# A change to a kernel

A Trainium2 kernel in raw Bass. Each change is traced through the code before it is run; then its result is given, and at the end why.

## The inputs

From the reference program:

~~~python
D_MODEL = 1024
BATCH = 1
SEQ = 512
DEPTH = 1
DEC_BATCH = 8
DEC_SEQ = 1
PAST_LEN = 512
PAGE_SIZE = 128
D_MIX = D_MODEL
H_A = 6
DK_A = 64
DV_A = 64
CHUNK_A = 64
H_B = 6
DK_B = 32
DV_B = 64
H_C = 4
DH_C = 64
DILATED_PAIRS = ((128, 1), (512, 4), (2048, 16))
QB_C = 128
QB_B = 128
N_GROUPS = 4
EXPERTS_PER_GROUP = 4
N_EXPERTS = N_GROUPS * EXPERTS_PER_GROUP
TOP_K_IN_GROUP = 2
D_FF_E = 512
PLE_DIM = 256
RMS_EPS = 1e-6
MASK_VALUE = -1e30
COL_SIZES = (H_A * DK_A, H_A * DK_A, H_A * DV_A, H_A * DV_A,
             H_B * 2 * DK_B, H_B * 2 * DK_B, H_B * DV_B,
             H_C * DH_C, H_C * DH_C, H_C * DH_C,
             H_C * DH_C, H_C * DH_C, H_C * DH_C,
             H_C * DH_C, H_C * DH_C, H_C * DH_C)
N_IN = 2 * H_A * DK_A + 2 * H_A * DV_A + 2 * H_B * 2 * DK_B + H_B * DV_B + 3 * len(DILATED_PAIRS) * H_C * DH_C
kernel_name = 'hybrid_hgrn2_diffattn_dilated_hmoe_step'
~~~

The reference program's inputs, by name, type and shape:

~~~text
x_prompt: float32 [1, 512, 1024]
x_sample: float32 [8, 1, 1024]
state_hgrn: float32 [1, 8, 6, 64, 64]
cache_k_diff: float32 [1, 40, 128, 6, 2, 32]
cache_v_diff: float32 [1, 40, 128, 6, 64]
cache_win128: float32 [1, 8, 128, 2, 4, 64]
cache_win512: float32 [1, 8, 512, 2, 4, 64]
cache_win2048: float32 [1, 8, 512, 2, 4, 64]
page_table: int32 [8, 4]
p_prompt: float32 [1, 1, 512, 256]
p_sample: float32 [1, 8, 1, 256]
norm_mix: float32 [1, 1024]
w_in: float32 [1, 1024, 4992]
hgrn_lb_logits: float32 [1, 384]
hgrn_norm: float32 [1, 64]
diff_lambda: float32 [1, 4, 32]
diff_norm: float32 [1, 64]
w_out: float32 [1, 1024, 1024]
norm_ffn: float32 [1, 1024]
router_group_w: float32 [1, 1024, 4]
router_group_b: float32 [1, 4]
router_expert_w: float32 [1, 1024, 16]
router_expert_b: float32 [1, 16]
moe_w_gate: float32 [1, 16, 1024, 512]
moe_w_up: float32 [1, 16, 1024, 512]
moe_w_down: float32 [1, 16, 512, 1024]
norm_ple: float32 [1, 1024]
ple_w_gate: float32 [1, 1024, 1024]
ple_w_proj: float32 [1, 256, 1024]
norm_final: float32 [1024]
~~~

## The kernel

This version passes the check below. Parts that the changes do not touch are left out, as marked.

~~~python
import numpy as np
import concourse.bass as bass
from concourse import mybir
from contextlib import ExitStack
F32 = mybir.dt.float32
BF16 = mybir.dt.bfloat16
I32 = mybir.dt.int32
U8 = mybir.dt.uint8
ALU = mybir.AluOpType
ACT = mybir.ActivationFunctionType
AX = mybir.AxisListType
P = 128
D = 1024
DC = D // P
SEQ = 512
NT = SEQ // P
NS = 8
NTOK = SEQ + NS
N_IN = 4992
SLAB = 384
# ... lines 21 to 24 left out
HA = HB = 6
HC = 4
# ... lines 27 to 39 left out
CAPW = FF * DC * 2 + D * FC
# ... lines 41 to 51 left out
PART = 2
PE_STEPS = ("lev_mm", "kt", "h_out", "h_state", "dst_v", "dst_o")
# ... lines 54 to 61 stand in the diff
        col = s * SLAB
        if s < 7:
            kinds = ("FM", "FM", "TM", "TM", "FM", "FM", "TM")[s]
            if kinds == "FM":
                units += [("FM", s, c * P, P, (s, c)) for c in range(3)]
            else:
                units += [("TM", s, 0, SLAB, (s, i)) for i in range(NT)]
        else:
            g, half = divmod(col - C_COL, 768)
            if half == 0:
                units += [("FM", s, c * P, P, (7 + g, c)) for c in range(3)]
            else:
                units += [("FM", s, 0, P, (7 + g, 3))]
                units += [("TM", s, P, 2 * P, (7 + g, i)) for i in range(NT)]
        units.append(("SM", s, 0, SLAB, None))
        units[-1], units[-2] = units[-2], units[-1]
    out = []
    for n, un in enumerate(units):
        out.append(un)
        if n and units[n - 1][0] == "SM":
            out.append(("SS", units[n - 1][1], 0, SLAB, None))
    if out[-1][0] == "SM":
        out.append(("SS", out[-1][1], 0, SLAB, None))
    return out
def unit_marks(units):
    last = {sl: max(u for u in range(len(units)) if units[u][1] == sl and units[u][0] != "SS") for sl in range(NSLAB)}
    summed = {units[u][1]: u for u in range(len(units)) if units[u][0] == "SS"}
    return last, summed
# ... lines 90 to 95 left out
def schedule(units):
    last, summed = unit_marks(units)
    steps, todo = [], [(u, c, c + PART) for u, un in enumerate(units) for c in ((0,) if un[0] == "SS" else range(0, DC, PART))]
    def project_one():
        u, c0, c1 = todo.pop(0)
        steps.append(("proj", u, c0, c1))
        at = ORDER.index(units[u][1])
        if u == last[units[u][1]] and c1 == DC and at + 2 < NSLAB:
            steps.append(("slab", at + 2))
            if at < 8:
                steps.extend([("copy", 1 + x, at) for x in range(2)])
            elif at < 10:
                steps.extend([("copy", 0, 4 * (at - 8) + x) for x in range(4)])
    def project(upto):
        while todo and todo[0][0] <= upto:
            project_one()
    def weave(seq, share):
        owed = 0
# ... lines 114 to 122 left out
    steps.append(("samp_t",))
    project(last[1] + 2)
    steps.append(("act_fn",))
    project(last[1] + 4)
    steps.append(("log_f",))
    project(max(last[2], summed[2]))
    steps.append(("state_in",))
# ... lines 130 to 132 left out
    h.append(("lev_d", 0))
    for i in range(NT):
        h += [("io_a", i), ("lev_mm", i, 0), ("io_b", i)]
        for l in range(1, LEVELS + 1):
            j = i * LEVELS + l - 1
            if j + 1 < nlev:
                h.append(("lev_d", j + 1))
            h += [("lev_q", j), ("lev_cp", i, l - 1), ("lev_mm", i, l)]
            if l == 3:
                h.append(("kt", i))
# ... lines 143 to 145 left out
    steps.append(("state_out",))
    project(last[6])
    nd = NT * HB
    d = []
    for n in range(nd + 2):
        if n < nd:
            d.append(("d_s", n))
        if 1 <= n <= nd:
            d.append(("d_t", n - 1))
        if n >= 2:
            d.append(("d_pv", n - 2))
    c = []
    nc_ = 4 * NT
    for n in range(nc_ + 2):
        if n < nc_:
            c.append(("c_s", n))
        if 1 <= n <= nc_:
# ... lines 163 to 177 stand in the diff
            at_q = k + Q_LAG
            steps += [("q_out",), ("cached", 0, 0), ("cached", 1, 0)]
        if at_q is not None and keys and k >= at_q:
            b = keys[0][1]
# ... lines 182 to 215 stand in the diff
        def sb(name, shape, dt=F32):
# ... lines 217 to 222 left out
        EXPERT = sb("EXPERT", [P, 2 * CAPW])
        slab = [EXPERT[:, k * DC * SLAB:(k + 1) * DC * SLAB].rearrange("p (c n) -> p c n", c=DC) for k in range(2)]
        at0 = 2 * DC * SLAB
        cF = EXPERT[:, at0:at0 + 12 * SEQ].rearrange("p (g q t) -> p g q t", g=NG, q=4)
        at0 += 12 * SEQ
        iT = EXPERT[:, at0:at0 + NT * SLAB].rearrange("p (i n) -> p i n", i=NT)
        at0 += NT * SLAB
        gT = EXPERT[:, at0:at0 + (NT + 1) * SLAB].rearrange("p (i n) -> p i n", i=NT + 1)
        at0 += (NT + 1) * SLAB
        bvT = EXPERT[:, at0:at0 + NT * SLAB].rearrange("p (i n) -> p i n", i=NT)
        at0 += NT * SLAB
        cvT = EXPERT[:, at0:at0 + NT * NG * 256].rearrange("p (g i n) -> p g i n", g=NG, i=NT)
        at0 += NT * NG * 256
        stS = EXPERT[:, at0:at0 + NS * SLAB // 2].rearrange("p (b c v) -> p b c v", b=NS, c=3)
        at0 += NS * SLAB // 2
        kdil = [EXPERT[:, at0 + k * NG * 256:at0 + (k + 1) * NG * 256].rearrange("p (g n) -> p g n", g=NG)
                for k in range(2)]
        at0 += 2 * NG * 256
        S = EXPERT[:, at0:at0 + SLAB].rearrange("p (c n) -> p c n", c=3)
        at0 += SLAB
        blk = EXPERT[:, at0:at0 + P]
        at0 += P
        Sadd = EXPERT[:, at0:at0 + SLAB].rearrange("p (c n) -> p c n", c=3)
        at0 += SLAB
        xS = EXPERT[:, at0:at0 + DC * 32].rearrange("p (c t) -> p c t", c=DC)
# ... lines 248 to 250 left out
        XM = sb("XM", [P, NT + 1, D])
# ... lines 252 to 256 left out
        dF_ = sb("dF", [P, 6 * SEQ])
        dF = dF_[:].rearrange("p (a c t) -> p a c t", a=2, c=3)
        rw = sb("rw", [P, DC, 20])
        rbias = sb("rbias", [P, 20])
        wk = sb("wk", [P, 2, 3 * SEQ])
        work, work2 = wk[:, 0], wk[:, 1]
        PT = sb("PT", [P, 2, SEQ])
# ... lines 264 to 276 left out
        ps = ctx.enter_context(nc.psum_tensor("ps", [P, 8, 512], F32))
# ... lines 278 to 290 left out
        one_col = small[:, 400:416]
        sel4 = small[:, 184:192]
# ... lines 293 to 299 stand in the diff
        k0 = 2 * PAGES * SLAB
        st0 = 2 * DC * SLAB + 12 * SEQ + 2 * NT * SLAB + (NT + 1) * SLAB + NT * NG * 256
        qrep = [aF_[:, k0:k0 + NQ], EXPERT[:, st0:st0 + NQ]]
        SC = aF_[:, k0 + NQ:k0 + NQ + 96].rearrange("p (g r) -> p g r", g=NG)
        SD = EXPERT[:, 2 * DC * SLAB + 12 * SEQ + 1152:2 * DC * SLAB + 12 * SEQ + 1536].rearrange("p (j r) -> p j r", j=PAGES)
# ... lines 305 to 307 left out
        assert k0 + PAST + 1 + NDIL + NG <= 9 * NTOK - 2 * SLAB
# ... lines 309 to 314 stand in the diff
        hms = ds[0:96, 0:12]
        mB = ds[0:96, 16:24]
# ... lines 317 to 331 left out
        names = """act_seq dve_seq pool_seq cload nload consts rstd_ok xn_ok xt_pe xt_ok gain_pe gain_ok unit_pe unit_ok outs
# ... lines 333 to 335 left out
            kr_pe kr_ok  stload kused bq_ok q_st dec_row pv_pe pv_ok dec_pe row_ok
            ot_pe dec_done vb_pe kv_ok s_new s_o_pe s_o_ok
            ro_sq ro_e ro_ok mt_pe mt_ok woload woload_last wo_pe hres_ok n2_e u_ok u_st ut_pe ut_ok rl_pe  rt_e gexp
# ... lines 339 to 341 left out
        S_ = {n: sem(n) for n in names}
        xload = [sem(f"xload{i}") for i in range(NT + 1)]
        slabload = [sem(f"slabload{k}") for k in range(2)]
        kr_out = [sem(f"kr_out{k}") for k in range(2)]
# ... lines 346 to 350 left out
        W = [EXPERT[:, k * CAPW:(k + 1) * CAPW] for k in range(2)]
        wg_ = [w[:, 0:DC * FF].rearrange("p (c n) -> p c n", c=DC) for w in W]
        wu_ = [w[:, DC * FF:2 * DC * FF].rearrange("p (c n) -> p c n", c=DC) for w in W]
        wd_ = [w[:, 2 * DC * FF:].rearrange("p (c n) -> p c n", c=FC) for w in W]
        WO_LATE = (8 * D, 10 * D)
        wout_ = [EXPERT[:, x:x + D] for x in [c * D for c in range(6)] + list(WO_LATE)]
        aflat = aF_[:]
        dflat = dF_[:]
        wflat = wk[:].rearrange("p a n -> p (a n)")
        xg = [aflat[:, k * D:(k + 1) * D] for k in range(2)]
        xgT = [aflat[:, (2 + k) * D:(3 + k) * D].rearrange("p (c t) -> p c t", c=DC) for k in range(2)]
        hb = [dflat[:, k * FF:(k + 1) * FF] for k in range(2)]
        hT = [dflat[:, (2 + k) * FF:(3 + k) * FF].rearrange("p (c t) -> p c t", c=FC) for k in range(2)]
        yb_ = [wflat[:, k * D:(k + 1) * D] for k in range(2)]
        Ub = [wflat[:, k * D:(k + 1) * D] for k in range(3)]
        RT = [aflat[:, k * D:(k + 1) * D].rearrange("p (c t) -> p c t", c=DC) for k in range(4)]
        u2d = dram("u2d", [NTOK, D])
        q_d = dram("q_d", [NS, NQ])
        Yd = dram("Yd", [MAXT * P, D])
# ... lines 370 to 404 left out
        ple_ = EXPERT[:, 0:DC * D].rearrange("p (c n) -> p c n", c=DC)
        nfin = EXPERT[:, DC * D:(DC + 1) * D]
        q0 = CAPW
        hnT = [EXPERT[:, q0 + k * D:q0 + (k + 1) * D].rearrange("p (c t) -> p c t", c=DC) for k in range(2)]
        q0 += 2 * D
        sig = [EXPERT[:, q0 + k * D:q0 + (k + 1) * D] for k in range(2)]
        z0 = CAPW + 2 * DC * FF
        plp_ = EXPERT[:, z0:z0 + PC * D].rearrange("p (c n) -> p c n", c=PC)
        z0 += PC * D
        prow = [EXPERT[:, z0 + k * PLE:z0 + (k + 1) * PLE] for k in range(T5)]
        z0 += T5 * PLE
        pTt = [EXPERT[:, z0 + k * PLE:z0 + (k + 1) * PLE].rearrange("p (c t) -> p c t", c=PC) for k in range(2)]
        assert z0 + 2 * PLE <= at0 - DC * 32
        xflat = xT[:].rearrange("p c t -> p (c t)")
        pproj = [xflat[:, k * D:(k + 1) * D] for k in range(NT)] + [samp_[:, N_IN - D:N_IN]]
        assert off[0] <= N_IN - D
        PTf = PT[:].rearrange("p a n -> p (a n)")
        ybuf = [[aflat[:, k * D:(k + 1) * D] for k in range(2)], [aflat[:, (2 + k) * D:(3 + k) * D] for k in range(2)]]
        UNITS = projection_units()
        NU = len(UNITS)
        LASTU, SUMU = unit_marks(UNITS)
# ... lines 426 to 428 left out
        PART0_LAST = max(SUMU[sl] for sl in range(NSLAB) if sl not in LATER)
# ... lines 430 to 432 left out
        CW = 256 + 2 * HC
        assert NT * CW <= DC * NTOK - NS * SLAB
        resid = xflat0[:, 0:NT * CW].rearrange("p (r n) -> p r n", r=NT)
        res_d = dram("res_d", [SEQ, CW])
# ... lines 437 to 441 left out
        MT_BANK = [2, 4, 2, 4, 0]
# ... lines 443 to 448 stand in the diff
        def f2(ap, n):
# ... lines 450 to 453 left out
        def _(sp):
# ... lines 455 to 463 left out
            def load_slab(at):
                if at >= 2:
                    sp.wait_ge(S_["unit_pe"], 1 + LASTU[ORDER[at - 2]])
# ... lines 467 to 487 left out
            def q_out():
                sp.wait_ge(S_["unit_ok"], SUMU[11] + 1)
# ... lines 490 to 496 left out
            def cached(b, kv):
# ... lines 498 to 500 left out
                elif kv == 1 and b < 2:
                    sp.wait_ge(S_["kused"], NS - 1 + b)
                elif kv == 1:
# ... lines 504 to 515 left out
                if kv == 0:
                    sp.dma_start(qrep[buf], q_d[b:b + 1, :].to_broadcast([P, NQ])).then_inc(ld, 16)
            def outputs():
                sp.wait_ge(S_["unit_ok"], NU)
                wo = a["w_out"][0].rearrange("(c p) n -> p c n", p=P)
                sp.dma_start(EXPERT[:, 0:6 * D].rearrange("p (c n) -> p c n", c=6), wo[:, 0:6]).then_inc(S_["woload"], 16)
                out(o["k_diff_sample"].rearrange("l b t h m d -> (l b t) (h m d)"), samp[:, 5 * SLAB:6 * SLAB])
                out(o["v_diff_sample"].rearrange("l b t h d -> (l b t) (h d)"), samp[:, 6 * SLAB:7 * SLAB])
                for g in range(NG):
                    c = C_COL + g * 768 + 256
                    out(o["win_sample"][g][0, :, WIN[g] - 1].rearrange("b k h d -> b (k h d)"), samp[:, c:c + 512])
                for i in range(NT):
                    out(o["v_diff_prompt"][0, 0, i * P:(i + 1) * P].rearrange("t h d -> t (h d)"), bvT[:, i])
                    for g in range(NG):
                        lo = i * P - (SEQ - WIN[g])
                        if lo >= 0:
                            rows_ = (o["win_prompt"][g][0, 0, lo:lo + P, 1].rearrange("t h d -> t (h d)") if g == 0 else
                                     o["win_prompt"][g][0, 0, :, 1].rearrange("(s r) h d -> r s (h d)", r=4)[i])
                            out(rows_, cvT[:, g, i])
            does = dict(slab=load_slab, copy=copy, state_in=state_in, state_out=state_out, q_out=q_out, cached=cached,
                        outputs=outputs)
            for step, *arg in STEPS:
                if step in does:
                    does[step](*arg)
# ... lines 540 to 546 stand in the diff
                src = a["x_prompt"][0, i * P:(i + 1) * P, :] if i < NT else a["x_sample"].rearrange("b t d -> (b t) d")
                sp.wait_ge(S_["mt_pe"], i + 1)
                sp.dma_start(XM[0:tile_rows(i), i, :], src).then_inc(xload[i], 16)
            sp.wait_ge(S_["outs"], 16 * n_out)
            wsrc = dict(wg=a["moe_w_gate"][0].rearrange("e (c p) n -> p (e c) n", p=P),
                        wu=a["moe_w_up"][0].rearrange("e (c p) n -> p (e c) n", p=P),
                        wd=a["moe_w_down"][0].rearrange("e (c p) n -> p (e c) n", p=P))
            nch = dict(wg=DC, wu=DC, wd=FC)
            wdst = dict(wg=wg_, wu=wu_, wd=wd_)
            sp.wait_ge(S_["ro_ok"], NT + 1)
            sp.dma_start(plp_, a["ple_w_proj"][0].rearrange("(c p) n -> p c n", p=P)).then_inc(S_["pload"], 16)
# ... lines 558 to 563 stand in the diff
                sp.wait_ge(S_["u_ok"], i + 1)
                sp.dma_start(u2d[i * P:i * P + tile_rows(i), :], Ub[i % 3][0:tile_rows(i), :]).then_inc(S_["u_st"], 16)
# ... lines 566 to 583 left out
            sp.dma_start(nfin, a["norm_final"].rearrange("(o n) -> o n", o=1).to_broadcast([P, D])).then_inc(S_["pleload"], 16)
# ... lines 585 to 590 left out
            sp.wait_ge(kr_out[0], KR_ALL[0])
            sp.wait_ge(kr_out[1], KR_ALL[1])
# ... lines 593 to 595 left out
        def _(pool):
# ... lines 597 to 641 left out
            pool.wait_ge(S_["dec_done"], 1)
# ... lines 643 to 690 left out
        def _(act):
# ... lines 692 to 720 left out
            def proj(u, k0, k1):
# ... lines 722 to 749 left out
                s.activation(dst, src, ACT.Copy, scale=scale).then_inc(S_["unit_ok"], 1)
            def samp_t():
                act.wait_ge(S_["samp_t_pe"], 1)
                s.activation(aF[:, 0:2, :, SEQ:NTOK].rearrange("p a c t -> p (a c) t"),
                             ps[:, 2, 0:48].rearrange("p (a t) -> p a t", a=6), ACT.Copy).then_inc(S_["samp_t_ok"], 1)
            def act_fn():
                act.wait_ge(S_["samp_t_ok"], 1)
                act.wait_ge(S_["unit_ok"], LASTU[1] + 1)
# ... lines 758 to 768 left out
            def gate_fn():
# ... lines 770 to 785 left out
            def kt(i):
# ... lines 787 to 790 left out
                s.activation(PT[:, 0, 0:SLAB], ps[:, 7, 0:SLAB], ACT.Copy).then_inc(S_["kt_ok"], 1)
            def h_out(i):
                act.wait_ge(S_["h_out_pe"], i + 1)
                s.activation(XM[:, i, 0:SLAB].rearrange("p (c e v) -> p c e v", c=3, e=2),
                             ps[:, 6, 0:SLAB].rearrange("p (c e v) -> p c e v", c=3, e=2),
                             ACT.Copy).then_inc(S_["h_out_ok"], 1)
# ... lines 797 to 808 left out
            def d_t(n):
# ... lines 810 to 813 left out
                s.activation(PT[:, n % 2, 0:K], ps[:, 6, 0:K], ACT.Copy).then_inc(S_["d_t_ok"], 1)
            def d_pv(n):
                i, h = divmod(n, HB)
                if h == HB - 1:
                    act.wait_ge(S_["d_o_pe"], n + 1)
                    s.activation(XM[:, i, SLAB:2 * SLAB], ps[:, 7, 0:SLAB], ACT.Copy).then_inc(S_["d_o_ok"], 1)
            def stats(n):
# ... lines 821 to 823 left out
                return bst[:, x, 2 * c:2 * c + 2], bst[:, x, HC + 2 * c:HC + 2 * c + 2]
            def c_s(n):
                K = unit_keys(n) * P
                act.wait_ge(S_["c_max"], n + 1)
                if n < 2:
                    act.wait_ge(S_["d_t_pe"], NT * HB)
# ... lines 830 to 832 left out
                for e in range(2):
                    last = s.activation(wk[:, n % 2, e * 2 * P:e * 2 * P + K], ps[:, 2 + 2 * (n % 2) + e, 0:K], ACT.Exp,
                                        bias=nm[:, e:e + 1], accum_out=dn[:, e:e + 1])
                last.then_inc(S_["c_exp"], 1)
            def c_t(n):
# ... lines 838 to 841 left out
                else:
                    act.wait_ge(S_["d_o_pe"], NT * HB)
                s.activation(PT[:, n % 2, 0:N], ps[:, 6, 0:N], ACT.Copy).then_inc(S_["c_t_ok"], 1)
            def c_pv(n):
                kind, x, c = CU[n]
                if kind == "res" and c == 1:
                    act.wait_ge(S_["c_o_pe"], n + 1)
                    s.activation(resid[:, x, 0:256], ps[:, 7, 0:256],
                                 ACT.Copy).then_inc(S_["res_ok"], 1)
                    act.wait_ge(S_["res_ok"], x + 1)
                    act.dma_start(res_d.rearrange("(s r) n -> r s n", r=4)[x], resid[:, x]).then_inc(S_["res_st"], 16)
                    if x == NT - 1:
                        act.wait_ge(S_["res_st"], 16 * NT)
                        back_ = res_d.rearrange("(i p) n -> p i n", p=P)
                        act.dma_start(XM[:, 0:NT, 2 * SLAB:D], back_[:, :, 0:256]).then_inc(S_["res_ld"], 16)
                        act.dma_start(resn, back_[:, :, 256:CW]).then_inc(S_["res_ld"], 16)
                if kind == "band" and c == 1:
                    act.wait_ge(S_["mg_d"], x + 1)
                    g_ = mgw[x % 2]
                    s.activation(g_[:, 0:2 * HC], g_[:, 0:2 * HC], ACT.Exp).then_inc(S_["mg_e"], 1)
            def krows(u):
                i, groups = KU[u]
# ... lines 864 to 881 stand in the diff
                s.activation(RC, RC, ACT.Exp, bias=st32[:, 0:1], accum_out=st32[:, 1:2]).then_inc(S_["row_exp"], 1)
            def dst_v(b):
                if b == 0:
                    act.wait_ge(S_["h_st_ok"], NT)
                    act.wait_ge(S_["h_out_pe"], NT)
                    s.activation(fex, bF[:, :, SEQ:NTOK], ACT.Exp).then_inc(S_["row_exp"], 1)
            def ro(i):
# ... lines 889 to 892 left out
            def mt(i):
                r = tile_rows(i)
                act.wait_ge(S_["mt_pe"], i + 1)
                s.activation(xT[:, :, i * P:i * P + r] if i < NT else xS[:, :, 0:NS],
                             ps[:, MT_BANK[i]:MT_BANK[i] + 2, :].rearrange("p b (c t) -> p (b c) t", c=4)[:, :, 0:r],
                             ACT.Copy).then_inc(S_["mt_ok"], 1)
            does = dict(proj=proj, samp_t=samp_t, act_fn=act_fn, log_f=log_f, gate_fn=gate_fn, lev_q=lev_q, io_a=io_a, kt=kt, h_out=h_out, d_s=d_s,
                        d_t=d_t, d_pv=d_pv, c_s=c_s, c_t=c_t, c_pv=c_pv, krows=krows, dec_soft=dec_soft, dst_v=dst_v,
                        ro=ro, mt=mt)
# ... lines 902 to 904 left out
            mt(NT)
            def inv_rms(i, sem_name):
# ... lines 907 to 909 left out
                seq(s.activation(ssq[0:r, i:i + 1], ssq[0:r, i:i + 1], ACT.Ln, bias=epsc[0:r, :], scale=1.0 / D))
                s.activation(rstd[0:r, i:i + 1], ssq[0:r, i:i + 1], ACT.Exp, scale=-0.5).then_inc(S_[sem_name], 1)
            def sample_parts(bank, count):
                act.wait_ge(S_["sp_pe"], count)
                s.activation(PTf, ps[:, bank:bank + 2, :].rearrange("p b n -> p (b n)"),
                             ACT.Copy).then_inc(S_["sp_cp"], 1)
# ... lines 916 to 920 left out
            def pcolumns(i):
# ... lines 922 to 925 left out
                s.activation(pTt[i % 2][:, :, 0:r], ps[:, 2 + i % 2, 0:2 * P].rearrange("p (c t) -> p c t", c=PC)[:, :, 0:r],
                             ACT.Copy).then_inc(S_["pp_c"], 1)
            def pproducts(i):
                r = tile_rows(i)
                act.wait_ge(S_["pp_m"], i + 1)
                s.activation(pproj[i][0:r], ps[0:r, 4 + 2 * (i % 2):6 + 2 * (i % 2), :].rearrange("p b n -> p (b n)"),
                             ACT.Copy).then_inc(S_["pp_o"], 1)
# ... lines 933 to 954 left out
            def back(j1, j, b, n_st):
                act.wait_ge(S_["ht_pe"], j1)
                s.activation(dflat[:, (2 + b) * FF:(3 + b) * FF], ps[:, 2 + 2 * b, :], ACT.Copy).then_inc(S_["ht_ok"], 1)
# ... lines 958 to 960 left out
                s.activation(yb_[b][:, 0:FF], ps[:, 6, :], ACT.Copy).then_inc(S_["ya_ok"], 1)
# ... lines 962 to 1001 left out
        def _(dve):
# ... lines 1003 to 1027 left out
            v.tensor_copy(xS[:, :, 0:NS], xT[:, :, SEQ:NTOK]).then_inc(S_["xt_ok"], 1)
# ... lines 1029 to 1088 left out
            def gate_fn():
                dve.wait_ge(S_["unit_ok"], max(LASTU[3], SUMU[3]) + 1)
# ... lines 1091 to 1151 left out
            def h_state(i):
# ... lines 1153 to 1160 left out
                else:
                    dve.wait_ge(S_["consts"], 5)
# ... lines 1163 to 1168 stand in the diff
                    dve.wait_ge(S_["d_exp"], n - 1)
# ... lines 1170 to 1175 stand in the diff
                W = wk[:, n % 2, :]
# ... lines 1177 to 1179 left out
                v.scalar_tensor_tensor(out=W[:, 0:K], in0=W[:, SEQ:SEQ + K], scalar=r[:, 1:2], in1=W[:, 0:K],
# ... lines 1181 to 1188 left out
            def c_pv(n):
# ... lines 1190 to 1197 left out
                both = g_[:, 0:2 * HC].rearrange("p (a h) -> p a h", a=2)
                top, tot = g_[:, 8:12], g_[:, 12:16]
                seq(v.tensor_tensor(top, resn[:, x, 0:HC], bst[:, x, 0:HC], ALU.min))
                v.tensor_tensor(g_[:, 0:HC], top, bst[:, x, 0:HC], ALU.subtract)
                v.tensor_tensor(g_[:, HC:2 * HC], top, resn[:, x, 0:HC], ALU.subtract).then_inc(S_["mg_d"], 1)
                dve.wait_ge(S_["mg_e"], x + 1)
                v.tensor_tensor(g_[:, 16:20], g_[:, 0:HC], bst[:, x, HC:2 * HC], ALU.mult)
                seq(v.tensor_tensor(tot, g_[:, HC:2 * HC], resn[:, x, HC:2 * HC], ALU.mult))
                seq(v.tensor_tensor(tot, tot, g_[:, 16:20], ALU.add))
                seq(v.reciprocal(tot, tot))
                seq(v.tensor_tensor(both, both, tot.unsqueeze(1).to_broadcast([P, 2, HC]), ALU.mult))
                out = XM[:, x, 2 * SLAB:D]
                seq(v.tensor_tensor(out.rearrange("p (h d) -> p h d", h=HC), out.rearrange("p (h d) -> p h d", h=HC),
                                    f2(g_[:, HC:2 * HC], 64), ALU.mult))
                dve.wait_ge(S_["c_o_pe"], n + 1)
                for h in range(HC):
# ... lines 1214 to 1216 left out
                                                  op0=ALU.mult, op1=ALU.add)
# ... lines 1218 to 1224 stand in the diff
                seq(v.tensor_reduce(mC, ident[0:32, 0:32].rearrange("p (b r) -> p b r", b=NS), AX.X, ALU.add))
# ... lines 1226 to 1236 left out
                for g in range(NG):
                    last = v.tensor_tensor(MC[:, g], snc[:, g].unsqueeze(1).to_broadcast([NS, NS, HC]),
                                           f2(ident[0:NS, 0:NS], HC), ALU.mult)
# ... lines 1240 to 1248 left out
            def dec_soft():
# ... lines 1250 to 1256 left out
            def dec_norm():
# ... lines 1258 to 1267 left out
            def dec_wt():
                dve.wait_ge(S_["bq_ok"], NS + 1)
                dve.wait_ge(S_["dec_pe"], 2)
                for j in range(PAGES):
                    v.tensor_reduce(ADz[:, j, :, 0:HB],
                                    ps[:, 0, j * 96:(j + 1) * 96].rearrange("p (b h m) -> p b h m", b=NS, m=2), AX.X, ALU.add)
                for g in range(NG):
                    r = (P, P, 32)[g]
                    v.tensor_copy(ACz[0:r, g, :, 0:HC], ps[0:r, 1, 32 * g:32 * g + 32].rearrange("p (b h) -> p b h", b=NS))
                v.tensor_reduce(anew[:, 0:6], ps[0:NS, 1, 128:140].rearrange("p (h m) -> p h m", m=2), AX.X, ALU.add)
                v.tensor_copy(anew[:, 8:20], ps[0:NS, 1, 144:156]).then_inc(S_["dec_row"], 1)
            def dec_v(u):
                b, win = divmod(u, 2)
                dve.wait_ge(S_["pv_pe"], u + 1)
                if win:
                    v.tensor_tensor(prodC[:, b].rearrange("p (h d) -> p h d", h=HC),
                                    ps[0:96, 1, 0:256].rearrange("p (h d) -> p h d", h=HC),
                                    f2(sel4[0:96, 0:HC], 64), ALU.mult).then_inc(S_["pv_ok"], 1)
                else:
                    v.tensor_tensor(prodD[:, b].rearrange("p (h d) -> p h d", h=HB),
                                    ps[:, 0, 0:SLAB].rearrange("p (h d) -> p h d", h=HB),
                                    f2(sel4[:, 0:HB], 64), ALU.mult).then_inc(S_["pv_ok"], 1)
            def dst_v(b):
# ... lines 1291 to 1295 left out
                for e in range(2):
                    h = slice(64 * e, 64 * e + 64)
                    last = v.tensor_tensor(stK[h, b], vb[h, :, e],
                                           f2(kF[h, :, SEQ + b], 64), ALU.mult)
                last.then_inc(S_["kv_ok"], 1)
            def dst_new():
# ... lines 1302 to 1307 left out
                seq(v.tensor_tensor(Qz, id8.rearrange("p (b e) -> p b e", b=NS).unsqueeze(1).to_broadcast([P, 3, NS, NS]),
                                    qF[:, :, SEQ:NTOK].unsqueeze(3).to_broadcast([P, 3, NS, NS]), ALU.mult))
# ... lines 1310 to 1316 left out
            def dec_out():
                dve.wait_ge(S_["ot_pe"], 2)
                md = dcst[:, 0:SLAB].rearrange("p (h d) -> p h d", h=HB)
                seq(v.tensor_tensor(md, samp[:, 6 * SLAB:7 * SLAB].rearrange("p (h d) -> p h d", h=HB),
                                    f2(anew[:, 0:6], 64), ALU.mult))
                seq(v.tensor_tensor(XM[0:NS, NT, SLAB:2 * SLAB], dcst[:, 0:SLAB], ps[0:NS, 0, 0:SLAB], ALU.add))
                out = XM[0:NS, NT, 2 * SLAB:D]
# ... lines 1324 to 1331 left out
                ins.then_inc(S_["dec_done"], 1)
                dve.wait_ge(S_["dec_done"], 1)
            def ro(i):
# ... lines 1335 to 1365 left out
            does = dict(act_fn=act_fn, log_f=log_f, gate_fn=gate_fn, lev_d=lev_d, lev_q=lev_q, lev_cp=lev_cp, io_a=io_a, io_b=io_b, h_state=h_state,
                        d_s=d_s, d_t=d_t, c_s=c_s, c_pv=c_pv, dec_new=dec_new, dec_q=dec_q, dec_soft=dec_soft, dec_norm=dec_norm, gate_mul=gate_mul,
                        dec_wt=dec_wt, dec_v=dec_v, dst_v=dst_v, dst_new=dst_new, dst_o=dst_o, dec_out=dec_out, ro=ro)
# ... lines 1369 to 1371 left out
            for i in range(T5):
# ... lines 1373 to 1379 left out
                if i >= 3:
# ... lines 1381 to 1388 stand in the diff
                if i >= 4:
# ... lines 1390 to 1478 left out
            def yhalf(j1, b, n_st):
# ... lines 1480 to 1482 left out
                v.tensor_copy(yb_[b][:, FF:D], ps[:, 7, :]).then_inc(S_["yb_ok"], 1)
# ... lines 1484 to 1533 left out
        def _(pe):
# ... lines 1535 to 1548 left out
            def proj(u, k0, k1):
# ... lines 1550 to 1554 left out
                if k0 == 0 and u >= 2:
                    pe.wait_ge(S_["unit_ok"], u if kind == "SS" and UNITS[u - 1][0] == "SM" else u - 1)
                for c in range(k0, k1):
# ... lines 1558 to 1560 left out
                    elif kind == "TM":
                        i = at[1]
                        rows_ = cols(xT[:, c, 0:SEQ])[:, i] if at[0] > 7 else xT[:, c, i * P:(i + 1) * P]
# ... lines 1564 to 1572 left out
            def samp_t():
                pe.wait_ge(S_["unit_ok"], SUMU[1] + 1)
# ... lines 1575 to 1622 left out
            def d_s(n):
                i, h = divmod(n, HB)
                K = (i + 1) * P
                if n == 0:
                    pe.wait_ge(S_["unit_ok"], LASTU[6] + 1)
# ... lines 1628 to 1640 left out
            def d_t(n):
                i = n // HB
# ... lines 1643 to 1647 left out
                for k in range(i + 1):
                    last = t.transpose(ps[:, 6, k * P:(k + 1) * P], wk[:, n % 2, k * P:(k + 1) * P], ident[:])
                last.then_inc(S_["d_t_pe"], 1)
            def d_pv(n):
                i, h = divmod(n, HB)
# ... lines 1653 to 1661 left out
                last.then_inc(S_["d_o_pe"], 1)
            def c_s(n):
# ... lines 1664 to 1670 stand in the diff
                own = slice(x * P, (x + 1) * P)
# ... lines 1672 to 1681 left out
            def c_t(n):
# ... lines 1683 to 1685 left out
                else:
                    pe.wait_ge(S_["d_t_ok"], NT * HB)
                nk = unit_keys(n)
                for e in range(2):
                    for k in range(nk):
                        last = t.transpose(ps[:, 6, (e * nk + k) * P:(e * nk + k + 1) * P],
                                           wk[:, n % 2, e * 2 * P + k * P:e * 2 * P + (k + 1) * P], ident[:])
                last.then_inc(S_["c_t_pe"], 1)
            def c_pv(n):
# ... lines 1695 to 1698 left out
                elif c == 0 and kind == "res":
                    pe.wait_ge(S_["res_ok"], x)
                elif c == 0 and x == 0:
                    pe.wait_ge(S_["res_ok"], NT)
                elif c == 0:
# ... lines 1704 to 1713 left out
            def krows(u):
# ... lines 1715 to 1720 stand in the diff
                    blocks = [dF[:, 1, c, i * P:(i + 1) * P] for c in range(3)]
# ... lines 1722 to 1725 left out
                last.then_inc(S_["kr_pe"], 1)
            def dec_soft():
                pe.wait_ge(S_["kused"], NS)
                pe.wait_ge(S_["dec_row"], 1)
                pe.wait_ge(S_["unit_ok"], NU)
# ... lines 1731 to 1737 left out
                    last = t.matmul(ps[0:32, 1, 321 + g:322 + g], MC[:, g].rearrange("p b h -> p (b h)"), ones[0:NS, 0:1],
                                    start=True, stop=True)
# ... lines 1740 to 1746 stand in the diff
                t.transpose(ps[:, 1, 32:64], RC[:, P:2 * P], ident[0:32, 0:32])
                t.transpose(ps[0:32, 1, 64:96], RC[:, 2 * P:2 * P + 32], ident[0:32, 0:32])
# ... lines 1749 to 1752 left out
            def dst_v(b):
# ... lines 1754 to 1756 left out
                elif b >= 2:
# ... lines 1758 to 1769 left out
            def dec_v(u):
# ... lines 1771 to 1773 left out
                else:
                    pe.wait_ge(S_["pv_ok"], u - 1)
# ... lines 1776 to 1786 left out
            def dec_out():
                pe.wait_ge(S_["pv_ok"], 2 * NS)
                for b in range(NS):
                    last = t.matmul(ps[0:NS, 0, 0:SLAB], one_col[:, NS - b:2 * NS - b], prodD[:, b],
                                    start=(b == 0), stop=(b == NS - 1))
                last.then_inc(S_["ot_pe"], 1)
                for b in range(NS):
                    last = t.matmul(ps[0:NS, 1, 0:256], one_col[0:96, NS - b:2 * NS - b], prodC[:, b],
                                    start=(b == 0), stop=(b == NS - 1))
                last.then_inc(S_["ot_pe"], 1)
            def mt(i):
                r = tile_rows(i)
# ... lines 1799 to 1803 left out
                elif i == NT:
                    pe.wait_ge(S_["dec_done"], 1)
                elif i >= 2:
# ... lines 1807 to 1812 left out
            does = dict(proj=proj, samp_t=samp_t, lev_mm=lev_mm, kt=kt, h_out=h_out, h_state=h_state, d_s=d_s,
                        d_t=d_t, d_pv=d_pv, c_s=c_s, c_t=c_t, c_pv=c_pv, krows=krows, dec_soft=dec_soft,
                        dec_wt=dec_wt, dst_v=dst_v, dst_o=dst_o, dec_v=dec_v, dec_out=dec_out, mt=mt)
# ... lines 1816 to 1823 left out
            pe.wait_ge(S_["woload"], 16)
# ... lines 1825 to 1835 left out
            def wout(i):
# ... lines 1837 to 1839 left out
                    pe.wait_ge(S_["hres_ok"], i - 1)
                if i == NT:
                    return sample_product(xS, wout_, 2)
                for c in range(DC):
                    if i == 0 and c == 6:
                        pe.wait_ge(S_["woload_last"], 32)
                    for hf in range(2):
                        last = t.matmul(ps[0:r, 2 + 2 * (i % 2) + hf, :], xT[:, c, i * P:i * P + r],
                                        wout_[c][:, hf * 512:(hf + 1) * 512], start=(c == 0), stop=(c == DC - 1))
                last.then_inc(S_["wo_pe"], 1)
# ... lines 1850 to 1862 left out
            mt(NT)
# ... lines 1864 to 2032 left out
~~~

## The check

Each version is built for the chip and then run in the instruction-level simulator with its race detector on. The run must end, and the outputs must be finite and agree with the reference within bounds. A version can fail by a data race, a semaphore race, a deadlock, NaN or inf, wrong values, a read of memory that it has not written, or a refusal by the build. The simulator fills memory that was never written with NaN and refuses most reads of bytes that still belong to an earlier tile.

## Change 1, to the kernel above

~~~diff
--- before.py
+++ after.py
@@ -54,8 +54,10 @@
 H_SHARE = 1.6
 D_SHARE = 1.8
 ORDER = (0, 1, 2, 4, 5, 6, 7, 9, 11, 8, 10, 12, 3)
-Q_LAG, Q_EVERY = 7, 4
+Q_LAG, Q_EVERY = 11, 5
 C_PACE = dict(dec_wt=3, dec_v=2)
+KR_EARLY = 4
+RO_EVERY = 10
 def projection_units():
     units = []
     for s in ORDER:
@@ -163,15 +165,17 @@
             c.append(("c_t", n - 1))
         if n >= 2:
             c.append(("c_pv", n - 2))
-    side = [("dec_soft",)] + [("krows", u) for u in range(3)] + [("dec_norm",)]
-    side += [("krows", u) for u in range(3, len(key_row_units()))] + [("dec_wt",)]
+    n_kr = len(key_row_units())
+    side = [("dec_soft",), ("krows", 0), ("dec_norm",)] + [("krows", u) for u in range(1, KR_EARLY)] + [("dec_wt",)]
     side += [("dec_v", u) for u in range(2 * NS)] + [("dec_out",)]
     keys, at_q = [("dec_q", b) for b in range(NS)], None
+    fresh = True
+    stop = len(units)
     owed = 0
     for k, st in enumerate(d):
         steps.append(st)
         owed += D_SHARE
-        while todo and owed >= 1:
+        while todo and todo[0][0] < stop and owed >= 1:
             project_one()
             owed -= 1
         if at_q is None and todo[0][0] > summed[11]:
@@ -182,34 +186,48 @@
             steps.append(keys.pop(0))
             steps.append(("cached", b + 2, 0) if b + 2 < NS else ("cached", b + 2 - NS, 1))
             at_q = k + Q_EVERY
-    project(len(units))
+        if fresh and (not todo or todo[0][0] > summed[12]):
+            fresh = False
+            steps.append(("dec_new",))
+    project(stop - 1)
     for _, b in keys:
         steps += [("dec_q", b), ("cached", b + 2, 0) if b + 2 < NS else ("cached", b + 2 - NS, 1)]
-    steps += [("gate_fn",), ("dec_new",), ("outputs",)]
-    free = 0
+    if fresh:
+        steps.append(("dec_new",))
+    free, ro, owed, open_ = 0, 0, 0, True
     for k, st in enumerate(c):
         steps.append(st)
-        if k == 4:
+        if todo:
+            project_one()
+        if open_ and not todo:
+            open_ = False
+            steps += [("gate_fn",), ("outputs",)]
+            free, ro = k + 1, k + 4
+            continue
+        if not todo and k == ro:
             steps.append(("gate_mul",))
-        if side and k >= free:
+        if not todo and k > ro and (k - ro) % RO_EVERY == 2 and (k - ro) // RO_EVERY < NT:
+            steps.append(("ro", (k - ro) // RO_EVERY))
+        if side and not todo and k >= free:
             steps.append(side.pop(0))
             kind = steps[-1]
             if kind[0] == "dec_v" and kind[1] % 2 and kind[1] // 2 + 2 < NS:
                 steps.append(("cached", kind[1] // 2 + 2, 1))
             free = k + C_PACE.get(kind[0], 1)
-        if k % 12 == 8 and k // 12 < NT:
-            steps.append(("ro", k // 12))
     for kind in side:
         steps.append(kind)
         if kind[0] == "dec_v" and kind[1] % 2 and kind[1] // 2 + 2 < NS:
             steps.append(("cached", kind[1] // 2 + 2, 1))
-    steps += [("ro", NT)] + [("mt", i) for i in range(NT)]
-    return steps
+    late = [("krows", u) for u in range(KR_EARLY, n_kr)]
+    for i in range(NT):
+        steps += [("mt", i)] + late[:1]
+        late = late[1:]
+    return steps + late + [("ro", NT)]
 def key_row_units():
     out = []
     for i in range(NT):
-        out += [(i, None), (i, (1, 2))]
-    return out + [(NT - 1, (0,))]
+        out.append((i, (1, 2)))
+    return out + [(i, None) for i in range(NT)] + [(NT - 1, (0,))]
 def hybrid_kernel(nc, a, o):
     ctx = ExitStack()
     with ctx:
@@ -293,7 +311,6 @@
         NDIL = 2 * P + 32
         stK = work2.rearrange("p (b c v) -> p b c v", b=NS, c=3)
         part = [kdil[0].rearrange("p g n -> p (g n)")[:, 0:SLAB], work[:, 2 * SEQ:2 * SEQ + SLAB]]
-        kst = [wk[:, k, 2 * SEQ:3 * SEQ] for k in range(2)]
         kpage = [aF_[:, k * PAGES * SLAB:(k + 1) * PAGES * SLAB].rearrange("p (j n) -> p j n", j=PAGES)
                  for k in range(2)]
         NQ = SLAB + NG * 256
@@ -309,6 +326,7 @@
         ADz = EXPERT[:, st0:st0 + PAGES * NS * 32].rearrange("p (j b r) -> p j b r", j=PAGES, b=NS)
         z1 = st0 + NS * SLAB // 2 + 2 * NG * 256
         ACz = EXPERT[:, z1:z1 + NG * NS * 32].rearrange("p (g b r) -> p g b r", g=NG, b=NS)
+        kst = [[wk[:, k, 2 * SEQ:3 * SEQ] for k in range(2)], [EXPERT[:, z1 + k * SLAB:z1 + (k + 1) * SLAB] for k in range(2)]]
         prodC = dF_[0:96, 0:NS * 256].rearrange("p (b n) -> p b n", b=NS)
         prodD = xT[:].rearrange("p c t -> p (c t)")[:, DC * NTOK - NS * SLAB:].rearrange("p (b n) -> p b n", b=NS)
         ds = EXPERT[:, 2 * DC * SLAB + 12 * SEQ:2 * DC * SLAB + 12 * SEQ + NT * SLAB]
@@ -443,6 +461,7 @@
         KU = key_row_units()
         KR_DMAS = [len(gs_ or (0,)) for _, gs_ in KU]
         KR_ALL = [16 * sum(KR_DMAS[k::2]) for k in range(2)]
+        KR_FIRST = [16 * sum(KR_DMAS[k:KR_EARLY:2]) for k in range(2)]
         KPER = 2 * PAGES // 2 + NG
         Q_STORES = 16 * 10
         block = ctx.enter_context(nc.Block())
@@ -540,7 +559,7 @@
             n_out = outs[0]
             wo = a["w_out"][0].rearrange("(c p) n -> p c n", p=P)
             sp.wait_ge(S_["c_s_pe"], NCU // 2)
-            sp.wait_ge(S_["kr_pe"], len(KU))
+            sp.wait_ge(S_["kr_pe"], KR_EARLY)
             for k in range(2):
                 sp.dma_start(wout_[6 + k], wo[:, 6 + k]).then_inc(S_["woload_last"], 16)
             for i in range(NT + 1):
@@ -558,6 +577,8 @@
             for i in range(T5):
                 src = a["p_prompt"][0, 0, i * P:(i + 1) * P, :] if i < NT else a["p_sample"][0].rearrange("b t d -> (b t) d")
                 sp.dma_start(prow[i][0:tile_rows(i), :], src).then_inc(S_["pload"], 16)
+            sp.wait_ge(kr_out[0], KR_ALL[0])
+            sp.wait_ge(kr_out[1], KR_ALL[1])
             for k in ("wg", "wu"):
                 sp.dma_start(wdst[k][1], wsrc[k][:, nch[k]:2 * nch[k]]).then_inc(wload[k][1], 16)
             for i in range(NT + 1):
@@ -864,18 +885,21 @@
                 act.wait_ge(S_["kr_pe"], u + 1)
                 if u >= 2:
                     act.wait_ge(kr_out[u % 2], 16 * sum(KR_DMAS[u % 2:u:2]))
+                if u == KR_EARLY:
+                    act.wait_ge(S_["ot_pe"], 2)
+                stage = kst[u >= KR_EARLY][u % 2]
                 w = SLAB if groups is None else 256 * len(groups)
-                s.activation(kst[u % 2][:, 0:w], ps[:, u % 2, 0:w], ACT.Copy).then_inc(S_["kr_ok"], 1)
+                s.activation(stage[:, 0:w], ps[:, u % 2, 0:w], ACT.Copy).then_inc(S_["kr_ok"], 1)
                 act.wait_ge(S_["kr_ok"], u + 1)
                 if groups is None:
                     act.dma_start(o["k_diff_prompt"][0, 0, i * P:(i + 1) * P].rearrange("t h m d -> t (h m d)"),
-                                  kst[u % 2][:, 0:SLAB]).then_inc(kr_out[u % 2], 16)
+                                  stage[:, 0:SLAB]).then_inc(kr_out[u % 2], 16)
                     return
                 for k, g in enumerate(groups):
                     lo = i * P - (SEQ - WIN[g])
                     rows_ = (o["win_prompt"][g][0, 0, lo:lo + P, 0].rearrange("t h d -> t (h d)") if g == 0 else
                              o["win_prompt"][g][0, 0, :, 0].rearrange("(s r) h d -> r s (h d)", r=4)[i])
-                    act.dma_start(rows_, kst[u % 2][:, 256 * k:256 * (k + 1)]).then_inc(kr_out[u % 2], 16)
+                    act.dma_start(rows_, stage[:, 256 * k:256 * (k + 1)]).then_inc(kr_out[u % 2], 16)
             def dec_soft():
                 act.wait_ge(S_["row_ok"], 1)
                 s.activation(RD, RD, ACT.Exp, bias=st96[:, 0:1], accum_out=st96[:, 1:2])
@@ -1163,6 +1187,8 @@
                     v.tensor_tensor(S, src, bm, ALU.mult).then_inc(S_["h_st_ok"], 1)
                 dve.wait_ge(S_["h_st_ok"], i + 1)
             def d_s(n):
+                if n:
+                    weigh(n - 1)
                 K = (n // HB + 1) * P
                 dve.wait_ge(S_["d_s_pe"], n + 1)
                 if n >= 2:
@@ -1170,6 +1196,9 @@
                 v.tensor_reduce(negm[:, 2 * (n % 2):2 * (n % 2) + 2], ps[:, 2 + 2 * (n % 2):4 + 2 * (n % 2), 0:K],
                                 AX.X, ALU.max, negate=True).then_inc(S_["d_max"], 1)
             def d_t(n):
+                if n == NT * HB - 1:
+                    weigh(n)
+            def weigh(n):
                 K = (n // HB + 1) * P
                 dve.wait_ge(S_["d_exp"], n + 1)
                 r = rec[:, 2 * (n % 2):2 * (n % 2) + 2]
@@ -1218,7 +1247,7 @@
                 last.then_inc(S_["c_o_ok"], 1)
             samp3 = samp[:, C_COL:].rearrange("b (g s n) -> b g s n", g=NG, s=3)
             def dec_new():
-                dve.wait_ge(S_["unit_ok"], NU)
+                dve.wait_ge(S_["unit_ok"], SUMU[12] + 1)
                 seq(v.tensor_reduce(hms, ident[0:96, 0:96].rearrange("p (b r) -> p r b", b=NS), AX.X, ALU.add))
                 seq(v.tensor_reduce(mB, ident[0:96, 0:96].rearrange("p (b r) -> p b r", b=NS), AX.X, ALU.add))
                 seq(v.tensor_reduce(hsel, ident[0:32, 0:32].rearrange("p (b r) -> p r b", b=NS), AX.X, ALU.add))
@@ -1381,8 +1410,8 @@
                     dve.wait_ge(S_["u_st"], 16 * i)
                     dve.wait_ge(S_["ut_pe"], i - 2)
                 if i == 0:
-                    dve.wait_ge(kr_out[0], KR_ALL[0])
-                    dve.wait_ge(kr_out[1], KR_ALL[1])
+                    dve.wait_ge(kr_out[0], KR_FIRST[0])
+                    dve.wait_ge(kr_out[1], KR_FIRST[1])
                 v.tensor_scalar(Ub[i % 3][0:r, :], XM[0:r, i, :], rstd[0:r, i:i + 1], None,
                                 ALU.mult).then_inc(S_["u_ok"], 1)
                 dve.wait_ge(S_["ut_pe"], i + 1)
@@ -1664,7 +1693,7 @@
                 kind, x, c = CU[n]
                 K = unit_keys(n) * P
                 if n == 0:
-                    pe.wait_ge(S_["unit_ok"], NU)
+                    pe.wait_ge(S_["unit_ok"], max(LASTU[12], SUMU[12]) + 1)
                     pe.wait_ge(S_["d_exp"], NT * HB)
                 elif n >= 2:
                     pe.wait_ge(S_["c_exp"], n - 1)
@@ -1715,6 +1744,9 @@
                 i, groups = KU[u]
                 if u == 0:
                     pe.wait_ge(S_["row_ok"], 1)
+                elif u == KR_EARLY:
+                    pe.wait_ge(S_["pv_ok"], 2 * NS)
+                    pe.wait_ge(S_["dec_done"], 1)
                 elif u >= 2:
                     pe.wait_ge(S_["kr_ok"], u - 1)
                 if groups is None:
@@ -1740,7 +1772,7 @@
                 last.then_inc(S_["dec_pe"], 1)
             def dec_wt():
                 pe.wait_ge(S_["dec_row"], 2)
-                pe.wait_ge(S_["kr_ok"], len(KU))
+                pe.wait_ge(S_["kr_ok"], KR_EARLY)
                 for j in range(PAGES):
                     t.transpose(ps[:, 0, j * 96:(j + 1) * 96], RD[:, j * P:(j + 1) * P], ident[0:96, 0:96])
                 t.transpose(ps[:, 1, 0:32], RC[:, 0:P], ident[0:32, 0:32])
~~~

### Trace

1. Hunks in order.
 - Constants: `Q_LAG`, `Q_EVERY`, `KR_EARLY = 4`, `RO_EVERY = 10`.
 - `schedule`, side list and d loop: krows 0 to 3 stay on the decode side list, and `dec_new` may be emitted inside the d loop.
 - `schedule`, c loop: `gate_fn`, `outputs`, `gate_mul` and `ro` are re-placed. The tail interleaves `mt` with late krows and ends with `ro(NT)`.
 - `key_row_units`: window pairs first, then the diff keys, then `(3,(0,))`.
 - `kst`: two pairs, the second in EXPERT at `z1`.
 - `KR_FIRST` is new. SP waits on `kr_pe` for 4, and gets `kr_out` waits before the wg/wu loads.
 - ACT krows: choice of stage and an `ot_pe` wait.
 - DVE: `weigh` split out of `d_t`, `dec_new` wait lowered, `KR_FIRST` before `Ub`.
 - PE: `c_s` wait lowered, krows waits at u = 4, `dec_wt` wait lowered to 4.

2. Units and schedule. `key_row_units` gives u0..u3 = (i,(1,2)), u4..u7 = (i,None), u8 = (3,(0,)), nine in all. `KR_DMAS` = [2,2,2,2,1,1,1,1,1]. `project(stop - 1)` is inclusive, so `todo` is empty before the c loop. At k=0, `gate_fn` and `outputs` are emitted, with free=1 and ro=4. `gate_mul` comes at k=4 and `ro` at k=6, 16, 26, 36. The tail is mt0, kr4, mt1, kr5, mt2, kr6, mt3, kr7, kr8, ro(NT). All nine krows are emitted once.

3. Does `weigh` create a cycle? DVE at `d_s(n)` first runs `weigh(n - 1)`, which waits `d_exp` for n. That exponent needs `d_max` for n, made by DVE `d_s(n-1)` earlier. PE `d_t(n-1)` follows `d_s(n)` in the step list. The last `weigh(23)` runs at `d_t(23)`. Each n is weighed once, and no cycle appears.

4. Lowered waits. `dec_new` reads sample columns, and `SUMU[12] + 1` covers every slab but 3, which ORDER places last and which holds gate columns. `c_s` waits on slab 12's units. The remaining reads of `dec_new` are left out. PE `dec_soft` still waits `unit_ok` NU. Nothing printed contradicts these waits.

5. PSUM of krows. `ps[:, u % 2]` is bank 0 or 1. At u=4 PE waits `pv_ok` 16 and `dec_done` 1, so the decode readers of banks 0 and 1 are finished. u=5 waits `kr_ok` 4, u=8 waits `kr_ok` 7. `mt` 0 to 3 use banks 2 to 5. `mt(NT)` uses banks 0 and 1; its full waits are left out, but the printed `dec_done` wait alone would not cover kr8's evacuation. If it also waits on `ro(NT)`, the ACT queue order settles it, since the Trainium skill gives ScalarE as strict FIFO. This stays open on an unseen line.

6. Where is the second pair of `kst`? In floats: 2·DC·SLAB = 6144; cF ends at 12288; iT at 13824; gT at 15744; bvT at 17280; cvT at 20352 = st0. `z1` = 20352+1536+1536 = 23424. So `kst[1][0]` = 23424..23808 and `kst[1][1]` = 23808..24192, together exactly ACz (3·8·32 = 768). ACz is last read by PE `dec_v`. ACT at u=4 waits `ot_pe` 2, and PE matmuls complete in program order, so reuse against ACz closes with `act.wait_ge(S_["ot_pe"], 2)`.

7. Who else writes 23424..24192? z0 = CAPW + 2·DC·FF = 12288 + 8192 = 20480. `plp_` takes 2048, to 22528. `prow[k]` begins at 22528 + 256k, so `prow[3]` = 23296..23552 and `prow[4]` = 23552..23808. Both overlap `kst[1][0]`. `pTt` from 23808 overlaps `kst[1][1]`.

8. What orders the `prow` loads after the krows stores? SP issues them after `sp.wait_ge(S_["ro_ok"], NT + 1)`. The new lines `sp.wait_ge(kr_out[0], KR_ALL[0])` and its partner stand after the `prow` loop, so they do not guard the `prow` loads; the wg/wu loads right after them (12288..20480) do not touch the stage. On ACT, kr8 does the activation into `kst[1][0]`, waits `kr_ok` 9, and issues `act.dma_start(rows_, stage[:, 256 * k:256 * (k + 1)]).then_inc(kr_out[u % 2], 16)`, reading 23424..23680. Then comes `ro(NT)`. No printed wait for that DMA's completion lies between. ACT's u=8 wait, `16 * sum(KR_DMAS[0:8:2])` = 96, covers only u0, u2, u4, u6; `KR_ALL[0]` is 112.

9. Does something else order it? `outs` counts other stores, since krows use `kr_out`. DVE waits only `KR_FIRST` = 64 each, and later. `ro_ok` follows ACT's issue of the DMA, but an issued DMA is not a completed one: the Trainium skill says the completion semaphore is the ordering an author has, and that nothing orders DMAs across the 16 engines. So the write of `prow[3]` (all partitions, 23424..23552 shared) and of `prow[4]` (rows 0 to 7) has no order with kr8's read. A `kr_out` wait inside the unseen body of `ro` is not shown by any printed line; the old code put the guard at `Ub`, later than `ro`. This is a data race between two DMAs.

10. Sources of the late krows. They read `dF[:, 1, c, i * P:(i + 1) * P]`, the a=1 half of `dF_`, floats 1536..3072; c=0 is 1536..2048. `prodC = dF_[0:96, 0:NS * 256]` covers 0..2048. DVE `dec_v` with win writes `prodC[:, b]`: b=6 at 1536..1792, b=7 at 1792..2048. Formerly `dec_wt` waited `kr_ok` for all units, so keys were read first. Now it waits for 4, and u4 itself waits `pv_ok` 16, after all those writes. So u4 to u7 transpose decode products in place of the c=0 keys on partitions 0 to 95. The accesses are ordered, hence no race here, but `k_diff_prompt` gets wrong finite columns on every schedule.

11. Other late sources. u8 reads group 0 keys in cF, 6144..8192. Late `wout_` loads take 8192..9216 and 10240..11264, outside group 0; the `kr_pe` wait of 4 covers the window pairs. `wout_` 0 to 5 end at 6144. That closes by addresses.

12. Weighing. Two faults stand: the unordered `prow` loads against the kr8 store from `kst[1][0]`, and ordered but overwritten diff keys in `dF`. The value fault is certain, yet it is only seen when outputs are compared after the run. The race holds on every printed ordering too, and the detector would meet it during the run, before any comparison. The residual doubt is an unseen wait in `ro`, in which case wrong values would be the result. The forecast is failure, with a data race reported first.

Verdict before the run: it fails with a data race (chance of passing: 3 in 100).

### Result

The version failed with a data race.

~~~text
RaceCondition: Single-core race (core 0)
WRITE(EXPERT) without proper synchronization with prior op READ(EXPERT) that updates kr_out0 to 112, but this WRITE only waited on kr_out0 >= 96. Both are SDMA packets (numbered per (queue, engine) ring, over the whole run, in the order their producers registered them): prior is packets on HWDGE queue of Activation (qActDynamicHW) engines 0,1,2,3,4,5,6,7,8,9,10,11,12,13,14,15 (#28 on engine 0); current is packets on HWDGE queue of SP (qSPDynamicHW) engines 0,1,2,3,4,5,6,7,8,9,10,11,12,13,14,15 (#208 on engine 0): different DMA queues, and nothing but a waited semaphore orders packets across qu [cut]
Prior Instruction I-2241 : ACT DMACopy wait:S[kr_ok]>=9 out=[dt.float32@out_win128_prompt_set:[[512, 128], [1, 256]]] in=[dt.float32@EXPERT_set+23424:[[24576, 128], [1, 256]]] queue=qActDynamicHW mode=Copy oob_is_err=True cce_op=AluOpType.bypass single_packet=False ant_dge_precooked=True  update:S[kr_out0]+=16
Current Instruction I-1134 :  SP DMACopy out=[dt.float32@EXPERT_set+23296:[[24576, 128], [1, 256]]] in=[dt.float32@in_p_prompt_set+98304:[[256, 128], [1, 256]]] queue=qSPDynamicHW mode=Copy oob_is_err=True cce_op=AluOpType.bypass single_packet=False ant_dge_precooked=True  update:S[pload]+=16
~~~

## Trying a fix

Steps 7 to 9: I-2241 is kr8's store from 23424, taking `kr_out0` to 112; I-1134 is `prow[3]` at 23296, ordered only past 96. Wait for `KR_ALL` before `prow`. Step 10's `prodC[6]` and `prodC[7]` must also leave the keys; `kst[0][0]` is drained at 64.

~~~diff
--- before.py
+++ after.py
@@ -328,5 +328,6 @@
         ACz = EXPERT[:, z1:z1 + NG * NS * 32].rearrange("p (g b r) -> p g b r", g=NG, b=NS)
         kst = [[wk[:, k, 2 * SEQ:3 * SEQ] for k in range(2)], [EXPERT[:, z1 + k * SLAB:z1 + (k + 1) * SLAB] for k in range(2)]]
-        prodC = dF_[0:96, 0:NS * 256].rearrange("p (b n) -> p b n", b=NS)
+        prodC = [dF_[0:96, b * 256:(b + 1) * 256] for b in range(6)]
+        prodC += [wk[0:96, 0, 2 * SEQ + b * 256:2 * SEQ + (b + 1) * 256] for b in range(2)]
         prodD = xT[:].rearrange("p c t -> p (c t)")[:, DC * NTOK - NS * SLAB:].rearrange("p (b n) -> p b n", b=NS)
         ds = EXPERT[:, 2 * DC * SLAB + 12 * SEQ:2 * DC * SLAB + 12 * SEQ + NT * SLAB]
@@ -575,9 +576,9 @@
             sp.wait_ge(S_["ro_ok"], NT + 1)
             sp.dma_start(plp_, a["ple_w_proj"][0].rearrange("(c p) n -> p c n", p=P)).then_inc(S_["pload"], 16)
+            sp.wait_ge(kr_out[0], KR_ALL[0])
+            sp.wait_ge(kr_out[1], KR_ALL[1])
             for i in range(T5):
                 src = a["p_prompt"][0, 0, i * P:(i + 1) * P, :] if i < NT else a["p_sample"][0].rearrange("b t d -> (b t) d")
                 sp.dma_start(prow[i][0:tile_rows(i), :], src).then_inc(S_["pload"], 16)
-            sp.wait_ge(kr_out[0], KR_ALL[0])
-            sp.wait_ge(kr_out[1], KR_ALL[1])
             for k in ("wg", "wu"):
                 sp.dma_start(wdst[k][1], wsrc[k][:, nch[k]:2 * nch[k]]).then_inc(wload[k][1], 16)
@@ -1310,5 +1311,7 @@
                 dve.wait_ge(S_["pv_pe"], u + 1)
                 if win:
-                    v.tensor_tensor(prodC[:, b].rearrange("p (h d) -> p h d", h=HC),
+                    if b == 6:
+                        dve.wait_ge(kr_out[0], KR_FIRST[0])
+                    v.tensor_tensor(prodC[b].rearrange("p (h d) -> p h d", h=HC),
                                     ps[0:96, 1, 0:256].rearrange("p (h d) -> p h d", h=HC),
                                     f2(sel4[0:96, 0:HC], 64), ALU.mult).then_inc(S_["pv_ok"], 1)
@@ -1824,5 +1827,5 @@
                 last.then_inc(S_["ot_pe"], 1)
                 for b in range(NS):
-                    last = t.matmul(ps[0:NS, 1, 0:256], one_col[0:96, NS - b:2 * NS - b], prodC[:, b],
+                    last = t.matmul(ps[0:NS, 1, 0:256], one_col[0:96, NS - b:2 * NS - b], prodC[b],
                                     start=(b == 0), stop=(b == NS - 1))
                 last.then_inc(S_["ot_pe"], 1)
~~~

All nine stores land before any `prow` write; `pTt` follows through `pload`. Six products fill only dF's 1536 query floats, and the other two fill the 512 floats of `kst[0][0]` after krows 0 and 2 reach 64. Late krows stage elsewhere, and `Ub` comes after `dec_out`. No wait forms a cycle by the printed order. The remaining risk is a left-out use of `prodC` or a value fault elsewhere in the rescheduling, so a pass is likelier than not. Chance of passing: 81 in 100.

The patched version passed the check.

The pass confirms the order of the stores before `prow`; the `prodC` move, never run alone, is not proven by itself, and the patched version was not run on a chip. The moved waits mend the reported race, the `prodC` move answers step 10, and the change's late krows stay. The move also rests on left-out uses of `part[1]`, which shares floats 1024 to 1408 of `wk[:, 0]` with `kst[0][0]`. "All nine stores" is false: nine units make thirteen stores, seven on `kr_out[0]` and six on `kr_out[1]`. The moved waits also hold back `prow[0]` to `prow[2]`, which end at 23296 and touch no stage; waiting before `prow[3]` would be enough.

## Why change 1 failed

The store ran on the Activation queue and the load on the SP queue, and by the message nothing but a waited semaphore orders packets of different DMA queues. The Trainium skill's page "DMA: Bandwidth & Descriptors" likewise names the full completion count as the ordering that an author has. The passing kernel kept `kst` in `wk`, which `prow` never touches, and DVE waited for `KR_ALL` before `Ub` reused those bytes. A chip could therefore send prompt rows into the window output (not run).

The trace in hindsight. Steps 7 to 9 decided it. The message settles step 9's doubt about a wait inside the unseen `ro`: no wait there orders the load behind the last store.

Step 10's second fault is real in the code, but its wrong values were not run. The patched version lacks it, because the products for b = 6 and 7 go to `kst[0][0]`, after a wait for its stores.

Steps 4, 5 and 6 lean on left-out lines (`dec_new` reads, `mt(NT)` waits, PE `dec_v`). The patch leaves those lines alone, so its pass in the simulator supports these steps.

To carry over. When a staging buffer moves to memory that later writes reuse, check that a wait for the full completion count of the stores that read it comes before the first overlapping write, unless that write follows them in the same ring, and recheck what overwrites a source whose reads were postponed.
